# A change to a kernel

A Trainium2 kernel in raw Bass. Each change is traced through the code before it is run; then its result is given, and at the end why.

## The inputs

From the reference program:

~~~python
D_MODEL = 1024
BATCH = 1
SEQ = 128
DEPTH = 1
DEC_BATCH = 1
DEC_SEQ = 256
PAST_LEN = 128
GRID_W = 64
GLA_HEADS = 4
GLA_DK = 128
GLA_DV = 256
GLA_QK = GLA_HEADS * GLA_DK
GLA_VW = GLA_HEADS * GLA_DV
GLA_RANK = 16
GLA_TAU = 16.0
CHUNK = 64
DIFF_HEADS = 8
DIFF_DH = 64
DIFF_QK = DIFF_HEADS * 2 * DIFF_DH
DIFF_VW = DIFF_HEADS * 2 * DIFF_DH
Q_BLOCK = 128
ROPE_BASE = 10000.0
ROPE_AXIS_DIM = DIFF_DH // 2
N_EXPERTS = 16
EXPERT_FF = 2816
CAPACITY_FACTOR = 2
EPS = 1e-6
IN_SIZES = (GLA_QK, GLA_QK, GLA_VW, GLA_VW, GLA_RANK, GLA_RANK, DIFF_QK, DIFF_QK, DIFF_VW, D_MODEL, D_MODEL)
IN_WIDTH = 2 * GLA_QK + 2 * GLA_VW + 2 * GLA_RANK + 2 * DIFF_QK + DIFF_VW + 2 * D_MODEL
kernel_name = 'hybrid_gla_diffattn_ec_dit_step'
~~~

The reference program's inputs, by name, type and shape:

~~~text
x_prompt: float32 [1, 128, 1024]
x_sample: float32 [1, 256, 1024]
cache_diff_k: float32 [1, 1, 128, 8, 2, 64]
cache_diff_v: float32 [1, 1, 128, 8, 128]
state_gla_fwd: float32 [1, 1, 4, 128, 256]
state_gla_bwd: float32 [1, 1, 4, 128, 256]
c: float32 [1, 1024]
c_ctx: float32 [1024]
w_mod: float32 [1, 1024, 6144]
b_mod: float32 [1, 6144]
w_in: float32 [1, 1024, 8224]
w_alpha_f: float32 [1, 16, 512]
b_alpha_f: float32 [1, 512]
w_alpha_b: float32 [1, 16, 512]
b_alpha_b: float32 [1, 512]
gla_norm_g: float32 [1, 256]
w_proj_a: float32 [1, 1024, 1024]
lambda_q1: float32 [1, 64]
lambda_k1: float32 [1, 64]
lambda_q2: float32 [1, 64]
lambda_k2: float32 [1, 64]
subln_g: float32 [1, 128]
w_proj_b: float32 [1, 1024, 1024]
w_out: float32 [1, 1024, 1024]
ln1_g: float32 [1, 1024]
ln1_b: float32 [1, 1024]
w_router: float32 [1, 1024, 16]
w_exp_gate: float32 [1, 16, 1024, 2816]
w_exp_up: float32 [1, 16, 1024, 2816]
w_exp_down: float32 [1, 16, 2816, 1024]
ln2_g: float32 [1, 1024]
ln2_b: float32 [1, 1024]
~~~

## The kernel

This version passes the check below. Parts that the changes do not touch are left out, as marked.

~~~python
from collections import namedtuple
from contextlib import ExitStack
import numpy as np
import concourse.bass as bass
from concourse import mybir
ALU = mybir.AluOpType
ACT = mybir.ActivationFunctionType
AX = mybir.AxisListType
F32 = mybir.dt.float32
I32 = mybir.dt.int32
U32 = mybir.dt.uint32
F32R = mybir.dt.float32r
P = 128
D = 1024
KT = D // P
SEQ, DEC, PAST = 128, 256, 128
T = (SEQ + DEC) // P
NT = T * P
BANK = 512
GRID_W = 64
GH, DK, DV, RANK, CHUNK = 4, 128, 256, 16, 64
NCH = NT // CHUNK
GLA_TAU = 16.0
AH, DH = 8, 64
NKEY = NT + PAST
LAM_INIT = 0.8 - 0.6
ROPE_HALF = DH // 4
NE, FF = 16, 2816
CAP_C, CAP_L = 2 * SEQ // NE, 2 * DEC // NE
SLOT = 64
LAT0, CTX0, END0 = 0, CAP_L, CAP_L + CAP_C
# ... lines 32 to 37 left out
ORDER = (1, 2, 0)
WCHUNKS = [("in", c0 + h * BANK) for c0, n in ((C_QA, 1), (C_KA, 1), (C_VA, 2), (C_QD, 2), (C_KD, 2), (C_VD, 2), (C_RA, 2),
# ... lines 40 to 49 left out
JOBS = []
# ... lines 51 to 59 left out
WO_ORDER = [(0, 0), (1, 0), (0, 1), (1, 1), (2, 0), (2, 1)]
# ... lines 61 to 71 left out
J_QD = _in_jobs("qd", C_QD, "a")
J_KD = _in_jobs("kd", C_KD, "a")
# ... lines 74 to 80 left out
J_WO = _out_jobs("wo", "out", WO_ORDER)
def copied_before(j, engine):
    return sum(1 for job in JOBS[:j] if job.engine == engine)
def first_job_of(chunk):
    return min(j for j, job in enumerate(JOBS) if job.chunk == chunk)
def last_job_of(chunk):
    return max(j for j, job in enumerate(JOBS) if job.chunk == chunk)
GLA_ITEMS = [(h, s) for h in range(GH) for s in range(2)]
GLA_TILES = {0: [0], 1: [1, 2]}
GLA_UPD = {0: [(0, 0), (0, 1), (1, 1), (1, 0)], 1: [(0, 2), (0, 3), (0, 4), (1, 5), (1, 4), (1, 3)]}
ATT_ITEMS = [(t, h) for t in range(T) for h in range(AH)]
F_HT, F_QT, F_KT, F_OA, F_OD = ((KT * f, KT) for f in range(5))
# ... lines 93 to 99 stand in the diff
    _at += _n
SM_N = _at
def host_constants():
    pos = np.arange(DEC)
# ... lines 104 to 120 left out
HALF = FF // 2
FCH = [(0, 4), (4, 8), (8, 11)]
UNIT = T * D
WS0 = RING - WSLOTS * KT * BANK
def trunk_layer(nc, x_prompt, x_sample, cache_k, cache_v, st_f, st_b, c, c_ctx, w_mod, b_mod, w_in,
                w_alpha_f, b_alpha_f, w_alpha_b, b_alpha_b, gla_g, w_pa, lq1, lk1, lq2, lk2, sub_g, w_pb,
# ... lines 127 to 133 stand in the diff
            return ctx.enter_context(nc.sbuf_tensor(name, shape, dt))
        def sem(name):
            return ctx.enter_context(nc.semaphore(name))
        def cols(t):
            return t.rearrange("p (k n) -> p k n", n=NT)
        with ExitStack() as parts:
            parts.enter_context(nc.sbuf_tensor("below_parts", [P, 2 * UNIT], F32))
            oaT_high, odT_high, oaT_low = (cols(parts.enter_context(nc.sbuf_tensor(n, [P, UNIT], F32R))[:])
                                           for n in ("oaT_high", "odT_high", "oaT_low"))
            parts.enter_context(nc.sbuf_tensor("below_slots", [P, WS0 - 5 * UNIT], F32))
            slots_r = [parts.enter_context(nc.sbuf_tensor(f"slot{i}_parts", [P, KT * BANK], F32R)) for i in range(WSLOTS)]
# ... lines 145 to 150 stand in the diff
        km = sb("km", [P, 2 * P], I32)
        cT = sb("cT", [P, KT, 32])
        sm = sb("sm", [P, SM_N])
        banks = ctx.enter_context(nc.psum_tensor("banks", [P, 8, BANK], F32))
        ident = kf[:, 0:P]
        ropec = kf[:, P:P + 64].rearrange("p (t a i) -> p t a i", t=2, a=2)
        ropes = kf[:, P + 64:P + 128].rearrange("p (t a i) -> p t a i", t=2, a=2)
        iota_c = kf[:, P + 128:P + 128 + T]
        def s(name, a=0, b=None):
            lo, hi = SM[name]
            return sm[:, lo + a:(lo + b if b is not None else hi)]
# ... lines 162 to 167 left out
        A, B, C = reg(0, UNIT), reg(UNIT, UNIT), reg(2 * UNIT, UNIT)
# ... lines 169 to 172 left out
        x_r, xn = rows(X[:]), rows(O2[:])
# ... lines 174 to 197 left out
        SV = [B[:, i * 1536:(i + 1) * 1536].rearrange("p (u v) -> p u v", v=DV) for i in range(2)]
# ... lines 199 to 203 left out
        vc = reg(7168, D)
        kc = reg(8192, D)
        rope_tmps = [A[:, 1024 + i * 256:1280 + i * 256] for i in range(4)]
        pp = [[Dm[:, (i * 4 + q) * 384:(i * 4 + q + 1) * 384] for q in range(4)] for i in range(2)]
        o_d = rows(O3[:])
        ra, ga, gb = rows(E), rows(O4[:]), rows(reg(0, UNIT))
# ... lines 210 to 216 stand in the diff
        sh2b = O2[:, D:3 * D].rearrange("p (g d) -> p g d", g=2)
        sc2b = O3[:, 0:2 * D].rearrange("p (g d) -> p g d", g=2)
# ... lines 219 to 229 stand in the diff
        idxT, gateT = H[:, 704:720], H[:, 720:736]
        slot_bc = H[:, 1024:1024 + NE * SLOT].rearrange("p (e s) -> p e s", e=NE)
# ... lines 232 to 244 stand in the diff
            r = GLA_UPD[q][u][1] % 2
            n = sum(1 for w, ch in GLA_UPD[q][:u] if ch % 2 == r)
# ... lines 247 to 288 left out
        tb_out = [sem("even_batches_copied"), sem("odd_batches_copied")]
# ... lines 290 to 321 left out
        od_rs = sem("att_norms")
        od_g = sem("att_normalised")
# ... lines 324 to 331 stand in the diff
        rt_exp = sem("router_exps")
# ... lines 333 to 340 stand in the diff
        land_u = [sem(f"up_quarter{i}_loaded") for i in range(4)]
        land_d = [sem(f"down_group{i}_loaded") for i in range(4)]
        gate_used = sem("gate_quarters_used")
# ... lines 344 to 354 stand in the diff
        hid_done = sem("hidden_ready")
# ... lines 356 to 367 left out
        def wait_job_copied(eng, j):
            who = JOBS[j].engine
            eng.wait_ge(job_out[who], copied_before(j, who) + 1)
# ... lines 371 to 376 left out
        def w_chunk(n):
            kind, c0 = WCHUNKS[n]
# ... lines 379 to 394 left out
        def _(sp):
# ... lines 396 to 410 left out
            def load_pieces(i0, i1):
                for i in range(i0, i1):
# ... lines 413 to 415 left out
                    sp.dma_start(piece[i % 2], w_mod[0, k * P:(k + 1) * P, 2 * D * (b + 1):2 * D * (b + 2)]).then_inc(ld_piece[i % 2], 16)
# ... lines 417 to 428 left out
            sp.dma_start(x_r[:, 0, :], x_prompt[0]).then_inc(ld_x2, 16)
            sp.dma_start(x_r[:, 1:3, :], x_sample[0].rearrange("(t p) d -> p t d", p=P)).then_inc(ld_x2, 16)
# ... lines 431 to 434 left out
            def down(e, g):
                a, b = DOWN_GROUPS[g]
                sp.dma_start(reg(DOWN0 + 2 * a * D, 2 * (b - a) * D).rearrange("p (i d) -> p i d", d=D),
# ... lines 438 to 444 stand in the diff
                if q >= 2:
# ... lines 446 to 463 left out
            for t in range(T):
                sp.wait_ge(f_ready, t + 1)
                dst = y_prompt[0] if t == 0 else y_sample[0, (t - 1) * P:t * P, :]
# ... lines 467 to 471 left out
        def _(pool):
# ... lines 473 to 514 left out
            for t in range(T):
                v = o_d[:, t, :].rearrange("p (h v) -> p h v", h=AH)
                pool.tensor_tensor(v, v, s("eb", AH * t, AH * t + AH)[:, :, None].to_broadcast((P, AH, P)), ALU.mult).then_inc(od_g, 1)
# ... lines 518 to 520 left out
            for g in range(2):
                pool.dma_start(g1b[:, g, :], mods[g, 2:3].to_broadcast((P, D))).then_inc(bc_loaded, 16)
                pool.dma_start(sc2b[:, g, :], mods[g, 4:5].to_broadcast((P, D))).then_inc(bc_loaded, 16)
            pool.dma_start(l1g, ln1_g.to_broadcast((P, D))).then_inc(bc_loaded, 16)
            pool.dma_start(wr, w_router[0].rearrange("(k p) e -> p k e", p=P)).then_inc(bc_loaded, 16)
            pool.dma_start(iota_r, k_r[1:2].to_broadcast((P, NT))).then_inc(bc_loaded, 16)
            pool.wait_ge(job_done, J_PB[-1] + 1)
            for g in range(2):
                pool.dma_start(sh2b[:, g, :], mods[g, 3:4].to_broadcast((P, D))).then_inc(bc_loaded, 16)
# ... lines 530 to 547 stand in the diff
        def _(pe):
            turned = [0]
            def batch(srcs):
                b = turned[0]
                if b >= 2:
                    pe.wait_ge(tb_out[b % 2], (b - 2) // 2 + 1)
                for i, src in enumerate(srcs):
                    x = pe.transpose(banks[:, 2 + b % 2, i * P:(i + 1) * P], src, ident)
                x.then_inc(tb_done, 1)
                turned[0] += 1
            def job(j, k0=0, k1=KT):
                kind, chunk, i, _, _ = JOBS[j]
# ... lines 560 to 573 left out
                else:
# ... lines 575 to 577 left out
                    last = j == last_job_of(chunk)
                    terms = [("lo", "hi"), ("hi", "hi"), ("hi", "lo")] if last else [("hi", "hi"), ("hi", "lo"), ("lo", "hi")]
                    for n, (wp, ap) in enumerate(terms):
                        w, a = (w_hi if wp == "hi" else w_lo), (a_hi if ap == "hi" else a_lo)
                        for k in range(k0, k1):
# ... lines 583 to 586 left out
                            if kind in o_split and n == 0 and k % 2 == 0:
                                pe.wait_ge(o_split[kind], k // 2 + 1)
# ... lines 589 to 595 stand in the diff
                        if last and n == 0 and k1 == KT:
# ... lines 597 to 767 left out
            for k in range(KT):
                batch([o_d[:, t, k * P:(k + 1) * P] for t in range(T)])
                job(J_GB[3], k, k + 1)
            for j in J_GB[4:]:
# ... lines 772 to 798 stand in the diff
            turn_tile(merged, 2)
            wait_tile(pe, F_M, 1)
            job(J_WO[1])
            job(J_WO[2])
# ... lines 803 to 846 stand in the diff
                        w4 = reg(((4 * m + q) % 6) * QUARTER, QUARTER).rearrange("p (k m w) -> p k w m", k=2, w=2)
                        for kk in range(2):
                            k = 2 * q + kk
# ... lines 850 to 856 stand in the diff
                for b, (i0, i1) in enumerate(FCH):
                    for i in range(i0, i1):
                        x = pe.transpose(banks[:, b, (i - i0) * P:(i - i0 + 1) * P], hid_cols[:, i, :], ident)
                    x.then_inc(hidt_done, 1)
                if last:
                    rows_so_far(range(3, 6))
                pe.wait_ge(hidt_cp, e * 3 + 3)
                wd = reg(DOWN0, FF // P * D).rearrange("p (i w d) -> p i w d", w=2, d=D)
                for g, (i0, i1) in enumerate(DOWN_GROUPS):
                    if last and g == 1:
                        rows_so_far(range(3))
                    pe.wait_ge(land_d[g], e * 16 + 16)
                    for i in range(i0, i1):
                        for dc in range(2):
                            for w in range(2):
                                x = pe.matmul(banks[64 * w:64 * w + 64, 6 + dc, :], hidT[:, i, 64 * w:64 * w + 64],
                                              wd[:, i, w, dc * BANK:(dc + 1) * BANK], start=(i == 0), stop=(i == FT - 1))
# ... lines 874 to 876 left out
                for t in range(T):
# ... lines 878 to 884 stand in the diff
            eng.wait_ge(tb_done, b + 1)
        def family_copies(eng, f, copy, parity, beside=None):
            for k in range(parity, KT, 2):
                wait_turned(eng, f[0] + k)
                copy(k, banks[:, 2 + k % 2, :]).then_inc(tb_out[parity], 1)
                if beside:
                    beside(k)
        def tile_copy(eng, f, n, dst, copy, parity):
            t = ORDER[n]
            wait_turned(eng, f[0] + 2 * n + parity)
            copy(dst[:, 4 * parity:4 * parity + 4, t * P:(t + 1) * P],
                 banks[:, 2 + parity, :].rearrange("p (k n) -> p k n", n=P)).then_inc(tb_out[parity], 1)
        @block.scalar
        def _(act):
            steps = [0]
            def link(x):
                steps[0] += 1
                x.then_inc(a_chain, 1)
                act.wait_ge(a_chain, steps[0])
            def cp(out, in_, scale=1.0):
                return act.activation(out, in_, ACT.Copy, scale=scale)
            def job_copy(j):
                kind, chunk, i, half, who = JOBS[j]
                assert who == "a"
                act.wait_ge(job_done, j + 1)
                b = banks[:, j % 2, :]
                if kind == "qa":
                    x = cp(qkT[:, 0, i, :], b[:, 0:NT], DK ** -0.5)
                else:
                    dst = {"va": va, "qd": qd, "kd": kd, "vd": vd, "ra": ra, "ga": ga, "gb": gb}[kind]
                    if kind == "ga":
                        act.wait_ge(kv_stored, 32)
                    if kind == "kd":
                        act.wait_ge(mod_stored, 16 * 8)
                    x = act.activation(dst[:, i, half * BANK:(half + 1) * BANK], b,
                                       ACT.Sigmoid if kind == "gb" else ACT.Copy)
                x.then_inc(job_out["a"], 1)
# ... lines 922 to 930 left out
            act.activation(s("std"), s("mv").rearrange("p (t w) -> p t w", w=2)[:, :, 1], ACT.Sqrt,
                           bias=s("eps")).then_inc(ln_std, 1)
# ... lines 933 to 1011 left out
            def exps(i):
# ... lines 1013 to 1017 left out
                for q in range(2):
                    m = 2 * (i % 2) + q
                    act.activation(pp[i % 2][q][:, 0:nk], banks[:, 2 + m, 0:nk], ACT.Exp, scale=DH ** -0.5,
                                   bias=s("nb", m, m + 1), accum_out=s("sum", m, m + 1)).then_inc(att_e, 1)
# ... lines 1022 to 1052 left out
            act.activation(O4[:], O4[:], ACT.Sigmoid).then_inc(gates_on, 1)
# ... lines 1054 to 1057 left out
            def merged_high(n):
                t = ORDER[n]
                for parity in range(2):
                    wait_turned(act, F_M[0] + 2 * n + parity)
                    cp(mT_high[:, 4 * parity:4 * parity + 4, t * P:(t + 1) * P],
                       banks[:, 2 + parity, :].rearrange("p (k n) -> p k n", n=P)).then_inc(mt_high, 1)
# ... lines 1064 to 1067 left out
            def router_exps(n):
                t = ORDER[n]
                act.wait_ge(rt_max, n + 1)
                act.activation(aff[:, t, :], banks[:, 4 + t, 0:NE], ACT.Exp, bias=rst[:, 3 + t:4 + t],
# ... lines 1072 to 1104 stand in the diff
                for b, (i0, i1) in enumerate(FCH):
# ... lines 1106 to 1111 stand in the diff
        @block.vector
        def _(dve):
            steps = [0]
            def note(x):
                steps[0] += 1
                return x.then_inc(v_chain, 1)
            def settle():
                dve.wait_ge(v_chain, steps[0])
# ... lines 1120 to 1136 stand in the diff
                assert who == "v"
                dve.wait_ge(job_done, j + 1)
                b = banks[:, j % 2, :]
                cs = slice(half * BANK, (half + 1) * BANK)
                g = min(i, 1)
                if kind == "ka":
                    x = dve.tensor_copy(qkT[:, 1, i, :], b[:, 0:NT])
                elif kind == "ab":
                    x = dve.tensor_copy(abT, b[:, 0:NT])
                elif kind == "al":
                    if i == 0:
                        dve.wait_ge(ld_small, 160)
                    x = dve.tensor_scalar(LG4[:, i // GH, i % GH, :], b[:, 0:NT], s("balpha", i, i + 1), None, ALU.add)
                elif kind == "pa":
                    x = dve.tensor_tensor(merged[:, i, cs], b, ga[:, i, cs], ALU.mult)
                elif kind == "pb":
                    link(dve.tensor_tensor(pbtmp, b, gb[:, i, cs], ALU.mult))
                    x = dve.tensor_tensor(merged[:, i, cs], merged[:, i, cs], pbtmp, ALU.add)
                elif kind == "wo":
                    link(dve.tensor_tensor(wotmp, b, g1b[:, g, cs], ALU.mult))
                    x = dve.scalar_tensor_tensor(out=x_r[:, i, cs], in0=x_r[:, i, cs], scalar=ALPHA, in1=wotmp,
                                                 op0=ALU.mult, op1=ALU.add)
                else:
                    if kind == "ga":
                        dve.wait_ge(kv_stored, 32)
                    dst = {"vd": vd, "ra": ra, "ga": ga}[kind]
                    x = dve.tensor_copy(dst[:, i, cs], b)
                x.then_inc(job_out["v"], 1)
                if kind in ("pb", "wo"):
                    dve.wait_ge(job_out["v"], copied_before(j, "v") + 1)
# ... lines 1167 to 1177 left out
                dve.tensor_scalar(xn[:, t, :], x_r[:, t, :], s("mv", 2 * t, 2 * t + 1), s("rstd", t, t + 1),
                                  ALU.subtract, ALU.mult).then_inc(xn_ready, 1)
# ... lines 1180 to 1184 left out
            dve.tensor_copy(s("sh1").rearrange("p (j i g) -> p i j g", j=2, g=2), mt[:, :, 0:2, 0:2]).then_inc(mod_ready, 1)
            dve.tensor_scalar(s("sc1").rearrange("p (j i g) -> p i j g", j=2, g=2), mt[:, :, 2:4, 0:2], 1.0, None,
                              ALU.add).then_inc(mod_ready, 1)
# ... lines 1188 to 1336 left out
            def difference(i):
# ... lines 1338 to 1340 left out
                p0, p1, pd, _ = (x[:, 0:nk] for x in pp[i % 2])
# ... lines 1342 to 1367 left out
            def split_columns(kind, k):
                src, high, low = {"pa": (oaT, oaT_high, oaT_low), "pb": (odT, odT_high, odT_low)}[kind]
# ... lines 1370 to 1373 left out
                dve.tensor_tensor(low[:, k:k + 2, :], src[:, k:k + 2, :], high[:, k:k + 2, :].bitcast(F32),
                                  ALU.subtract).then_inc(o_split[kind], 1)
# ... lines 1376 to 1389 left out
            def merged_low(n):
                t = ORDER[n]
# ... lines 1392 to 1398 stand in the diff
                if 0 < n < T:
# ... lines 1400 to 1407 stand in the diff
            dve.wait_ge(ld_x2, 32)
            for g in range(2):
                note(dve.tensor_scalar(sc2b[:, g, :], sc2b[:, g, :], 1.0, None, ALU.add))
# ... lines 1411 to 1418 stand in the diff
                link(dve.reciprocal(rst[:, 9 + t:10 + t], rst[:, 6 + t:7 + t]))
                dve.tensor_scalar(aff[:, t, :], aff[:, t, :], rst[:, 9 + t:10 + t], None, ALU.mult).then_inc(rt_aff, 1)
            def layer_norms(n):
# ... lines 1422 to 1451 stand in the diff
            job_copy(J_WO[2])
# ... lines 1453 to 1499 stand in the diff
                    dve.wait_ge(silu_done, e * 3 + b + 1)
                    dve.tensor_tensor(hid[:, i0 * P:i1 * P], hid[:, i0 * P:i1 * P], banks[:, 3 + b, 0:(i1 - i0) * P],
                                      ALU.mult).then_inc(hid_done, 1)
                dve.wait_ge(down_used, e * 4 + 4)
                for dc in range(2):
                    cs = slice(dc * BANK, (dc + 1) * BANK)
                    dve.tensor_tensor(yrow[:, cs], banks[:, 6 + dc, :], g2s[:, cs], ALU.mult).then_inc(y_cp, 1)
                if last:
                    return
                for t in range(T):
                    for dc in range(2):
                        n = 2 * t + dc
# ... lines 1512 to 1524 stand in the diff
                stats(t, sums).then_inc(f_var, 1)
# ... lines 1526 to 1549 left out
~~~

## The check

Each version is built for the chip and then run in the instruction-level simulator with its race detector on. The run must end, and the outputs must be finite and agree with the reference within bounds. A version can fail by a data race, a semaphore race, a deadlock, NaN or inf, wrong values, a read of memory that it has not written, or a refusal by the build. The simulator fills memory that was never written with NaN and refuses most reads of bytes that still belong to an earlier tile.

## Change 1, to the kernel above

~~~diff
--- before.py
+++ after.py
@@ -93,7 +93,7 @@
 F_M, F_H2 = ((5 * KT + 2 * T * f, 2 * T) for f in range(2))
 SM = {}
 _at = 0
-for _name, _n in (("sc1", 16), ("sh1", 16), ("bn", 36), ("mv", 6), ("std", 3), ("rstd", 3), ("eps", 1), ("one", 1),
+for _name, _n in (("sc1", 16), ("sh1", 16), ("bn", 36), ("mv", 6), ("std", 3), ("rstd", 3), ("nmr", 3), ("eps", 1), ("one", 1),
                   ("eb", 48), ("balpha", 8), ("gla_g", 2), ("sub_g", 1), ("dots", 2), ("edots", 2),
                   ("nlam", 1), ("mx", 4), ("nb", 4), ("sum", 4), ("rs", 4), ("msa", 12), ("rsa", 12)):
     SM[_name] = (_at, _at + _n)
@@ -127,7 +127,6 @@
                 w_out, ln1_g, ln1_b, w_router, w_gate, w_up, w_down, ln2_g, ln2_b, k_f, k_m, k_r,
                 y_prompt, y_sample, new_k, new_v, new_f, new_b):
     mods = nc.dram_tensor("mods", (2, 6, D), F32, kind="Internal").ap()
-    slot_tokens = nc.dram_tensor("slot_tokens", (NE, SLOT), F32, kind="Internal").ap()
     with ExitStack() as ctx:
         ctx.enter_context(nc.allow_non_contiguous_dma(reason="a few short vectors, one value per partition"))
         def sb(name, shape, dt=F32):
@@ -145,6 +144,8 @@
             X_r, H_r = (parts.enter_context(nc.sbuf_tensor(n, [P, UNIT], F32R)) for n in ("X_parts", "H_parts"))
             parts.enter_context(nc.sbuf_tensor("below_O2", [P, UNIT], F32))
             odT_low = cols(parts.enter_context(nc.sbuf_tensor("odT_low", [P, UNIT], F32R))[:])
+            parts.enter_context(nc.sbuf_tensor("below_O4", [P, UNIT], F32))
+            O4_r = parts.enter_context(nc.sbuf_tensor("O4_parts", [P, UNIT], F32R))
         ring = sb("ring", [P, RING])
         X, H, O1, O2, O3, O4 = (sb(n, [P, UNIT]) for n in ("X", "H", "O1", "O2", "O3", "O4"))
         kf = sb("kf", [P, CF_N])
@@ -210,7 +211,7 @@
         merged = rows(reg(UNIT, UNIT))
         oaT, odT = cols(E), cols(O2[:])
         pbtmp = spare[:, 2 * BANK:3 * BANK]
-        mT_high, mT_low = cols(H_r[:]), oaT_low
+        mT_high, mT_low = cols(H_r[:]), O4_r[:].rearrange("p (t k n) -> p k t n", t=T, n=P)
         wotmp = reg(WS0 - BANK, BANK)
         g1b = O1[:, 0:2 * D].rearrange("p (g d) -> p g d", g=2)
         l1g, l1b = O1[:, 2 * D:3 * D], O2[:, 0:D]
@@ -219,11 +220,11 @@
         wr = O3[:, 2 * D:2 * D + KT * NE].rearrange("p (k e) -> p k e", k=KT)
         iota_r = O3[:, 2560:2560 + NT]
         h2 = rows(O4[:])
+        lat_probs, context_probs = banks[0:NE, 7, 0:DEC], banks[0:NE, 5, 0:SEQ]
         h2T = cols(H[:])
         r0 = 2 * D + KT * NE
         aff = O3[:, r0:r0 + T * NE].rearrange("p (t e) -> p t e", t=T)
         rst = O3[:, r0 + 48:r0 + 64]
-        affT = O1[0:NE, D:D + NT]
         slots = O1[0:NE, D + 384:D + 512]
         gates = O1[0:NE, D + 512:D + 640]
         idxu = O1[0:NE, D + 640:D + 704].bitcast(U32)
@@ -232,13 +233,10 @@
         g2s, l2g, l2b = (O1[:, i * D:(i + 1) * D] for i in range(3))
         hid = O2[:, 0:HALF]
         hidT = O2[:, HALF:2 * HALF].rearrange("p (i n) -> p i n", n=P)
-        sel = O2[:, 2 * HALF:2 * HALF + T * SLOT].rearrange("p (t s) -> p t s", t=T)
-        xe = O3[:, 0:BANK]
-        xe_cols = xe.rearrange("p (n k) -> p k n", k=4)
+        sel = O2[:, 2 * HALF:2 * HALF + T * CAP_L].rearrange("p (t s) -> p t s", t=T)
         hid_cols = hid.rearrange("p (n i) -> p i n", i=FT)
-        def h2_half(t, w):
-            return h2[:, t, :].rearrange("p (n w k) -> p w n k", w=2, k=4)[:, w]
-        xeT = O3[:, BANK:2 * BANK].rearrange("p (i n) -> p i n", n=P)
+        h2_cols = O4[:].rearrange("p (t n k) -> p t k n", t=T, k=KT)
+        xeT = O3[:, BANK:2 * BANK].rearrange("p (k s) -> p k s", k=KT)
         yrow = O3[:, 2 * BANK:4 * BANK]
         selT = O3[:, 4 * BANK:4 * BANK + NT]
         def gla_up(q, u):
@@ -324,8 +322,10 @@
         bc_loaded = sem("broadcast_rows_loaded")
         x1_var = [sem("x1_variances"), sem("h2_variances")]
         x1_std = [sem("x1_deviations"), sem("h2_deviations")]
-        h2_part = sem("h2_scaled_by_vector")
+        x1_ready = sem("x1_and_its_norms")
         h2_norm = sem("h2_normalised_by_scalar")
+        h2_scaled = sem("h2_halves_scaled")
+        x_scaled = sem("x_scaled")
         h2_ready = [sem(f"h2_tile{n}_ready") for n in range(T)]
         rt_log = sem("router_logits")
         rt_max = sem("router_neg_max")
@@ -333,8 +333,11 @@
         rt_aff = sem("router_probs")
         rt_tr = sem("router_probs_turned")
         rt_slots = sem("slots_ready")
-        rt_stored = sem("slots_stored")
-        rt_bc = sem("slots_broadcast")
+        rt_lat = sem("latent_slots_ready")
+        rt_ctx = sem("context_slots_ready")
+        rt_first = sem("first_slots_broadcast")
+        rt_all = sem("slots_broadcast")
+        rt_bc = sem("slots_broadcast_copied")
         rt_tt = sem("slots_turned")
         rt_cols = sem("slot_columns_ready")
         land_g = [sem(f"gate_quarter{i}_loaded") for i in range(4)]
@@ -344,11 +347,7 @@
         up_used = sem("up_quarters_used")
         down_used = sem("down_groups_used")
         sel_ready = sem("selection_ready")
-        sel0_rows = sem("first_selection_rows")
-        sel0_turned = sem("first_selection_turned")
         selT_ready = sem("combination_ready")
-        xe_done = sem("expert_rows_done")
-        xe_cp = sem("expert_rows_copied")
         xet_done = sem("expert_columns_done")
         xet_cp = sem("expert_columns_copied")
         silu_done = sem("gate_silu")
@@ -438,7 +437,7 @@
                              w_down[0][e].rearrange("(p i) d -> p i d", p=P)[:, 2 * a:2 * b, :]).then_inc(land_d[g], 16)
             wait_family(sp, F_M)
             for q in range(4):
-                if q == 2:
+                if q == 3:
                     wait_job_copied(sp, J_WO[-1])
                 sp.dma_start(quarter(q), gate_up(0, 0, q)).then_inc(land_g[q], 16)
             for q in range(4):
@@ -530,18 +529,17 @@
             pool.dma_start(l1b, ln1_b.to_broadcast((P, D))).then_inc(bc_loaded, 16)
             for n in range(2):
                 t = ORDER[n]
-                if n == 0:
-                    pool.wait_ge(bc_loaded, 160)
+                g = min(t, 1)
                 pool.wait_ge(h2_norm, n + 1)
-                pool.tensor_tensor(h2[:, t, :], h2[:, t, :], sh2b[:, min(t, 1), :], ALU.add).then_inc(h2_ready[n], 1)
+                for w in range(2):
+                    cs = slice(w * BANK, (w + 1) * BANK)
+                    pool.tensor_tensor(h2[:, t, cs], h2[:, t, cs], sc2b[:, g, cs], ALU.mult).then_inc(h2_scaled, 1)
+                    pool.wait_ge(h2_scaled, 2 * n + w + 1)
+                    pool.tensor_tensor(h2[:, t, cs], h2[:, t, cs], sh2b[:, g, cs], ALU.add).then_inc(h2_ready[n], 1)
             wait_job_copied(pool, J_WO[-1])
             for p0, g in ((0, 1), (CAP_L, 0), (SLOT, 1), (SLOT + CAP_L, 0)):
                 pool.dma_start(g2s[p0:p0 + 32], mods[g, 5:6].to_broadcast((32, D))).then_inc(ld_g2, 16)
-            pool.wait_ge(rt_slots, 1)
-            pool.dma_start(slot_tokens, slots[:, 0:SLOT]).then_inc(rt_stored, 16)
-            pool.wait_ge(rt_stored, 16)
-            pool.dma_start(slot_bc, slot_tokens.rearrange("e s -> (e s)")[None].to_broadcast((P, NE * SLOT))).then_inc(rt_bc, 16)
-            pool.wait_ge(rt_tt, 1)
+            pool.wait_ge(rt_all, 1)
             pool.dma_start(l2g, ln2_g.to_broadcast((P, D))).then_inc(ld_end, 16)
             pool.dma_start(l2b, ln2_b.to_broadcast((P, D))).then_inc(ld_end, 16)
         @block.tensor
@@ -589,7 +587,9 @@
                             if j == J_QA[0]:
                                 pe.wait_ge(h_high if ap == "hi" else h_low, k // 2 + 1)
                             flags = dict(start=(n == 0 and k == 0), stop=(n == 2 and k == KT - 1))
-                            if kind in ("qa", "ka"):
+                            if kind == "wo" and ap == "lo":
+                                x = pe.matmul(out, a[:, k, i, :], w[:, k, :], **flags)
+                            elif kind in ("qa", "ka"):
                                 x = pe.matmul(out[:, 0:NT], w[:, k, i * P:(i + 1) * P], a[:, k, :], **flags)
                             else:
                                 x = pe.matmul(out, a[:, k, i * P:(i + 1) * P], w[:, k, :], **flags)
@@ -772,27 +772,32 @@
                 job(j)
             for j in J_PA:
                 job(j)
+            def turn_half(src, n, b):
+                t = ORDER[n]
+                batch([src[:, t, k * P:(k + 1) * P] for k in range(4 * b, 4 * b + 4)])
             def turn_tile(src, n):
-                t = ORDER[n]
                 for b in range(2):
-                    batch([src[:, t, k * P:(k + 1) * P] for k in range(4 * b, 4 * b + 4)])
+                    turn_half(src, n, b)
             for n, j in enumerate(J_PB):
                 job(j)
                 if n > T:
                     wait_job_copied(pe, J_PB[n - 1])
                     turn_tile(merged, n - T - 1)
-            def logits(n):
+            def logits(n, b):
                 t = ORDER[n]
-                for k in range(KT):
-                    if k % 4 == 0:
-                        pe.wait_ge(tb_out[k // 4], F_H2[0] // 2 + n + 1)
+                pe.wait_ge(tb_out[b], F_H2[0] // 2 + n + 1)
+                for k in range(4 * b, 4 * b + 4):
                     x = pe.matmul(banks[:, 4 + t, 0:NE], h2T[:, k, t * P:(t + 1) * P], wr[:, k, :],
                                   start=(k == 0), stop=(k == KT - 1))
-                x.then_inc(rt_log, 1)
+                if b:
+                    x.then_inc(rt_log, 1)
             def turn_probs(n):
                 t = ORDER[n]
                 pe.wait_ge(rt_aff, n + 1)
-                pe.transpose(banks[0:NE, 4 + t, 0:P], aff[:, t, :], ident).then_inc(rt_tr, 1)
+                pe.transpose(lat_probs[:, (t - 1) * P:t * P] if t else context_probs, aff[:, t, :], ident).then_inc(rt_tr, 1)
+            def keep_busy(n):
+                for _ in range(n):
+                    pe.matmul(banks[:, 0, 0:256], ident, kf[:, 0:256], start=True, stop=True)
             wait_tile(pe, F_M, 0)
             job(J_WO[0])
             wait_job_copied(pe, J_PB[-1])
@@ -803,44 +808,63 @@
             job(J_WO[3])
             wait_tile(pe, F_M, 2)
             job(J_WO[4])
-            pe.wait_ge(h2_ready[0], 1)
+            job(J_WO[5])
+            pe.wait_ge(h2_ready[0], 2)
             turn_tile(h2, 0)
-            job(J_WO[5])
-            logits(0)
-            pe.wait_ge(h2_ready[1], 1)
-            turn_tile(h2, 1)
-            turn_probs(0)
-            logits(1)
-            pe.wait_ge(h2_ready[2], 1)
-            turn_tile(h2, 2)
+            for b in range(2):
+                logits(0, b)
+            for n in (1, 2):
+                for b in range(2):
+                    pe.wait_ge(h2_ready[n], b + 1)
+                    turn_half(h2, n, b)
+                    if n == 2 and b:
+                        turn_probs(0)
+                    logits(n, b)
             turn_probs(1)
-            logits(2)
             turn_probs(2)
+            wait_job_copied(pe, J_WO[-1])
+            keep_busy(8)
+            def one_expert(e):
+                return ident[0:NE, e:e + 1].to_broadcast((NE, P))
+            def gather(e, t, start, stop):
+                s0 = LAT0 if t else CTX0
+                for k in range(KT):
+                    x = pe.matmul(banks[:, 6 + k // 4, k % 4 * SLOT + s0:k % 4 * SLOT + s0 + CAP_L], h2_cols[:, t, k, :], sel[:, t, :],
+                                  start=start, stop=stop, skip_group_check=True)
+                return x
+            pe.wait_ge(rt_lat, 1)
+            pe.matmul(banks[:, 1, 0:CAP_L], one_expert(0), slots[:, 0:CAP_L], start=True, stop=True).then_inc(rt_first, 1)
+            pe.wait_ge(sel_ready, 2)
+            for t in (1, 2):
+                gather(0, t, t == 1, t == 2)
+            keep_busy(2)
+            pe.wait_ge(rt_ctx, 1)
+            pe.matmul(banks[:, 1, CAP_L:SLOT], one_expert(0), slots[:, CAP_L:SLOT], start=True, stop=True).then_inc(rt_first, 1)
+            pe.wait_ge(sel_ready, 3)
+            gather(0, 0, True, True).then_inc(xet_done, 1)
             pe.wait_ge(rt_slots, 2)
-            pe.transpose(banks[:, 7, 0:NE], slots, ident[0:NE, 0:NE])
-            pe.transpose(banks[:, 7, NE:2 * NE], gates, ident[0:NE, 0:NE]).then_inc(rt_tt, 1)
-            pe.wait_ge(sel0_rows, 1)
-            for t in range(T):
-                x = pe.transpose(banks[:, 6, t * SLOT:(t + 1) * SLOT], selT[0:SLOT, t * P:(t + 1) * P], ident[0:SLOT, 0:SLOT])
-            x.then_inc(sel0_turned, 1)
+            pe.transpose(banks[:, 4, 0:NE], slots, ident[0:NE, 0:NE])
+            pe.transpose(banks[:, 4, NE:2 * NE], gates, ident[0:NE, 0:NE]).then_inc(rt_tt, 1)
+            for e in range(NE):
+                x = pe.matmul(banks[:, 2 + e // 8, e % 8 * SLOT:(e % 8 + 1) * SLOT], one_expert(e), slots[:, 0:SLOT], start=True, stop=True)
+            x.then_inc(rt_all, 1)
+            pe.wait_ge(rt_bc, 2)
             def rows_so_far(ns):
                 for n in ns:
                     t, dc = divmod(n, 2)
                     pe.matmul(banks[:, n, :], ident, x_r[:, t, dc * BANK:(dc + 1) * BANK],
                               start=True, stop=False, skip_group_check=True)
-            def expert(e, last=False):
-                pe.wait_ge(sel_ready, e * T + T)
+            def expert(e, first=False, last=False):
+                if not first:
+                    pe.wait_ge(sel_ready, e * T + T)
+                    for k in range(KT):
+                        for t in (1, 2, 0):
+                            s0 = LAT0 if t else CTX0
+                            x = pe.matmul(banks[:, 6 + k // 4, k % 4 * SLOT + s0:k % 4 * SLOT + s0 + CAP_L], h2_cols[:, t, k, :], sel[:, t, :],
+                                          start=(t != 2), stop=(t != 1))
+                    x.then_inc(xet_done, 1)
+                pe.wait_ge(xet_cp, 2 * e + 2)
                 pe.wait_ge(acc_done, e * 6 + 6)
-                for t in range(T):
-                    for w in range(2):
-                        x = pe.matmul(banks[64 * w:64 * w + 64, 3, :], sel[:, t, :], h2_half(t, w),
-                                      start=(t == 0), stop=(t == T - 1))
-                x.then_inc(xe_done, 1)
-                pe.wait_ge(xe_cp, e + 1)
-                for i in range(4):
-                    x = pe.transpose(banks[:, 4, i * P:(i + 1) * P], xe_cols[:, i, :], ident)
-                x.then_inc(xet_done, 1)
-                pe.wait_ge(xet_cp, e + 1)
                 for m, (land, used) in enumerate(((land_g, gate_used), (land_u, up_used))):
                     for q in range(4):
                         pe.wait_ge(land[q], e * 16 + 16)
@@ -850,7 +874,7 @@
                             for b, (i0, i1) in enumerate(FCH):
                                 for w in range(2):
                                     x = pe.matmul(banks[64 * w:64 * w + 64, 3 * m + b, 0:(i1 - i0) * P],
-                                                  xeT[:, k % 4, 64 * (k // 4):64 * (k // 4) + 64],
+                                                  xeT[:, k, :],
                                                   w4[:, kk, w, i0 * P:i1 * P], start=(k == 0), stop=(k == KT - 1))
                         x.then_inc(used, 1)
                 pe.wait_ge(hid_done, e * 3 + 3)
@@ -878,7 +902,8 @@
                     for dc in range(2):
                         pe.matmul(banks[:, 2 * t + dc, :], selT[:, t * P:(t + 1) * P], yrow[:, dc * BANK:(dc + 1) * BANK],
                                   start=not last, stop=True, skip_group_check=last).then_inc(comb_done, 1)
-            with pe.Fori(0, NE - 1) as e:
+            expert(0, first=True)
+            with pe.Fori(1, NE - 1) as e:
                 expert(e)
             expert(NE - 1, last=True)
         def wait_turned(eng, b):
@@ -1072,33 +1097,40 @@
                                accum_out=rst[:, 6 + t:7 + t]).then_inc(rt_exp, 1)
             def times_alpha(n):
                 t = ORDER[n]
-                act.wait_ge(h2_ready[n], 1)
                 act.activation(x_r[:, t, :], x_r[:, t, :], ACT.Copy, scale=ALPHA).then_inc(acc_done, 2)
             def x1_dev(n, m):
                 t = ORDER[n]
                 act.wait_ge(x1_var[m], n + 1)
                 act.activation(s("std", t, t + 1), s("mv", 2 * t + 1, 2 * t + 2), ACT.Sqrt, bias=s("eps")).then_inc(x1_std[m], 1)
             for n in range(2):
+                t = ORDER[n]
                 x1_dev(n, 0)
                 x1_dev(n, 1)
-                t = ORDER[n]
-                act.wait_ge(h2_part, n + 1)
-                act.activation(h2[:, t, :], h2[:, t, :], ACT.Copy, scale=s("rstd", t, t + 1)).then_inc(h2_norm, 1)
-                if n:
-                    times_alpha(0)
-                    router_exps(0)
-                for parity in range(2):
-                    tile_copy(act, F_H2, n, h2T, cp, parity)
+                act.wait_ge(x1_ready, n + 1)
+                act.activation(h2[:, t, :], x_r[:, t, :], ACT.Identity, scale=s("rstd", t, t + 1),
+                               bias=s("nmr", t, t + 1)).then_inc(h2_norm, 1)
+            for parity in range(2):
+                tile_copy(act, F_H2, 0, h2T, cp, parity)
             x1_dev(2, 0)
+            tile_copy(act, F_H2, 1, h2T, cp, 0)
             x1_dev(2, 1)
+            tile_copy(act, F_H2, 1, h2T, cp, 1)
+            router_exps(0)
+            for parity in range(2):
+                tile_copy(act, F_H2, 2, h2T, cp, parity)
+            router_exps(1)
+            router_exps(2)
+            act.wait_ge(h2_norm, 2)
+            times_alpha(0)
             times_alpha(1)
-            router_exps(1)
-            tile_copy(act, F_H2, 2, h2T, cp, 0)
-            router_exps(2)
+            act.wait_ge(h2_ready[2], 2)
             times_alpha(2)
-            with act.Fori(0, NE) as e:
-                act.wait_ge(xe_done, e + 1)
-                act.activation(xe, banks[:, 3, :], ACT.Copy).then_inc(xe_cp, 1)
+            act.wait_ge(xet_done, 1)
+            cp(xeT[:, 0:4, :], banks[:, 6, 0:4 * SLOT].rearrange("p (k s) -> p k s", s=SLOT)).then_inc(xet_cp, 1)
+            act.wait_ge(rt_all, 1)
+            for w in range(2):
+                cp(slot_bc[:, 8 * w:8 * w + 8, :], banks[:, 2 + w, :].rearrange("p (e s) -> p e s", s=SLOT)).then_inc(rt_bc, 1)
+            def expert(e):
                 act.wait_ge(gate_used, e * 4 + 4)
                 for b, (i0, i1) in enumerate(FCH):
                     act.activation(hid[:, i0 * P:i1 * P], banks[:, b, 0:(i1 - i0) * P], ACT.Silu).then_inc(silu_done, 1)
@@ -1106,6 +1138,11 @@
                     act.wait_ge(hidt_done, e * 3 + b + 1)
                     act.activation(hidT[:, i0:i1, :], banks[:, b, 0:(i1 - i0) * P].rearrange("p (i n) -> p i n", n=P),
                                    ACT.Copy).then_inc(hidt_cp, 1)
+            expert(0)
+            with act.Fori(1, NE) as e:
+                act.wait_ge(xet_done, e + 1)
+                act.activation(xeT[:, 0:4, :], banks[:, 6, 0:4 * SLOT].rearrange("p (k s) -> p k s", s=SLOT), ACT.Copy).then_inc(xet_cp, 1)
+                expert(e)
             for t in range(T):
                 act.wait_ge(f_var, t + 1)
                 act.activation(s("std", t, t + 1), s("mv", 2 * t + 1, 2 * t + 2), ACT.Sqrt, bias=s("eps")).then_inc(f_std, 1)
@@ -1120,17 +1157,21 @@
             def link(x):
                 note(x)
                 settle()
-            def stats(t, src=x_r):
+            def half_stats(t, w, src=x_r):
                 bn = s("bn").rearrange("p (t w n) -> p t w n", t=T, n=6)
-                for w in range(2):
-                    note(dve.bn_stats(bn[:, t, w, :], src[:, t, w * BANK:(w + 1) * BANK]))
+                note(dve.bn_stats(bn[:, t, w, :], src[:, t, w * BANK:(w + 1) * BANK]))
+            def stats(t, src=x_r, ws=(0, 1)):
+                bn = s("bn").rearrange("p (t w n) -> p t w n", t=T, n=6)
+                for w in ws:
+                    half_stats(t, w, src)
                 settle()
                 return dve.bn_aggr(s("mv", 2 * t, 2 * t + 2), bn[:, t].rearrange("p w n -> p (w n)"))
-            def affine(dst, t, g, b, src=x_r):
+            def rstd(t):
                 link(dve.reciprocal(s("rstd", t, t + 1), s("std", t, t + 1)))
-                link(dve.scalar_tensor_tensor(out=dst[:, t, :], in0=src[:, t, :], scalar=s("mv", 2 * t, 2 * t + 1), in1=g,
+            def affine(dst, t, g, b, src=x_r, cs=slice(0, D)):
+                link(dve.scalar_tensor_tensor(out=dst[:, t, cs], in0=src[:, t, cs], scalar=s("mv", 2 * t, 2 * t + 1), in1=g[:, cs],
                                               op0=ALU.subtract, op1=ALU.mult))
-                return dve.scalar_tensor_tensor(out=dst[:, t, :], in0=dst[:, t, :], scalar=s("rstd", t, t + 1), in1=b,
+                return dve.scalar_tensor_tensor(out=dst[:, t, cs], in0=dst[:, t, cs], scalar=s("rstd", t, t + 1), in1=b[:, cs],
                                                 op0=ALU.mult, op1=ALU.add)
             def job_copy(j):
                 kind, chunk, i, half, who = JOBS[j]
@@ -1392,7 +1433,7 @@
                 for parity in range(2):
                     dve.wait_ge(mt_high, 2 * n + parity + 1)
                     ks = slice(4 * parity, 4 * parity + 4)
-                    dve.tensor_tensor(mT_low[:, ks, t * P:(t + 1) * P], banks[:, 2 + parity, :].rearrange("p (k n) -> p k n", n=P),
+                    dve.tensor_tensor(mT_low[:, ks, t, :], banks[:, 2 + parity, :].rearrange("p (k n) -> p k n", n=P),
                                       mT_high[:, ks, t * P:(t + 1) * P].bitcast(F32), ALU.subtract).then_inc(tb_out[parity], 1)
             for n, j in enumerate(J_PB):
                 job_copy(j)
@@ -1400,8 +1441,8 @@
                     split(19, KT // 2 * (n - 1), KT // 2 * n)
                 if T <= n < T + 2:
                     split(20, KT // 2 * (n - T), KT // 2 * (n - T + 1))
-            merged_low(0)
-            merged_low(1)
+                if n > T:
+                    merged_low(n - T - 1)
             for k in range(0, KT, 2):
                 split(21, k, k + 2)
             dve.wait_ge(bc_loaded, 160)
@@ -1411,8 +1452,7 @@
             def softmax_max(n):
                 t = ORDER[n]
                 dve.wait_ge(rt_log, n + 1)
-                link(dve.tensor_reduce(rst[:, t:t + 1], banks[:, 4 + t, 0:NE], AX.X, ALU.max))
-                dve.tensor_scalar(rst[:, 3 + t:4 + t], rst[:, t:t + 1], -1.0, None, ALU.mult).then_inc(rt_max, 1)
+                dve.tensor_reduce(rst[:, 3 + t:4 + t], banks[:, 4 + t, 0:NE], AX.X, ALU.max, negate=True).then_inc(rt_max, 1)
             def softmax_scale(n):
                 t = ORDER[n]
                 dve.wait_ge(rt_exp, n + 1)
@@ -1422,30 +1462,20 @@
                 t = ORDER[n]
                 stats(t).then_inc(x1_var[0], 1)
                 dve.wait_ge(x1_std[0], n + 1)
+                rstd(t)
                 link(affine(x_r, t, l1g, l1b))
                 stats(t).then_inc(x1_var[1], 1)
-                if n == 2:
-                    softmax_max(1)
                 dve.wait_ge(x1_std[1], n + 1)
-                g = min(t, 1)
-                if n == 2:
-                    affine(h2, t, sc2b[:, g, :], sh2b[:, g, :]).then_inc(h2_ready[n], 1)
-                    return
-                link(dve.reciprocal(s("rstd", t, t + 1), s("std", t, t + 1)))
-                dve.scalar_tensor_tensor(out=h2[:, t, :], in0=x_r[:, t, :], scalar=s("mv", 2 * t, 2 * t + 1),
-                                         in1=sc2b[:, g, :], op0=ALU.subtract, op1=ALU.mult).then_inc(h2_part, 1)
-            def turned_probs(n):
-                t = ORDER[n]
-                dve.wait_ge(rt_tr, n + 1)
-                link(dve.tensor_copy(affT[:, t * P:(t + 1) * P], banks[0:NE, 4 + t, 0:P]))
-            def best(a, b, s0, cap):
-                for r in range(cap // 8):
-                    v = gates[:, s0 + 8 * r:s0 + 8 * r + 8]
-                    link(dve.max(v, affT[:, a:b]))
-                    note(dve.max_index(idxu[:, s0 + 8 * r:s0 + 8 * r + 8], v, affT[:, a:b]))
-                    if r < cap // 8 - 1:
-                        settle()
-                        link(dve.match_replace(affT[:, a:b], v, affT[:, a:b], -1.0))
+                rstd(t)
+                dve.tensor_scalar(s("nmr", t, t + 1), s("mv", 2 * t, 2 * t + 1), s("rstd", t, t + 1), -1.0,
+                                  ALU.mult, ALU.mult).then_inc(x1_ready, 1)
+            def best(probs, s0, r, rounds):
+                v = gates[:, s0 + 8 * r:s0 + 8 * r + 8]
+                link(dve.max(v, probs))
+                note(dve.max_index(idxu[:, s0 + 8 * r:s0 + 8 * r + 8], v, probs))
+                settle()
+                if r < rounds - 1:
+                    link(dve.match_replace(probs, v, probs, -1.0))
             job_copy(J_WO[0])
             job_copy(J_WO[1])
             merged_low(2)
@@ -1453,47 +1483,71 @@
             layer_norms(0)
             job_copy(J_WO[3])
             layer_norms(1)
-            job_copy(J_WO[4])
-            softmax_max(0)
-            softmax_scale(0)
-            job_copy(J_WO[5])
-            layer_norms(2)
-            softmax_scale(1)
-            tile_copy(dve, F_H2, 2, h2T, dve.tensor_copy, 1)
             note(dve.memset(slots, -1.0))
             note(dve.memset(gates, 0.0))
-            turned_probs(0)
-            turned_probs(1)
-            best(SEQ, NT, LAT0, CAP_L)
+            t = ORDER[2]
+            job_copy(J_WO[4])
+            half_stats(t, 0)
+            job_copy(J_WO[5])
+            stats(t, ws=(1,)).then_inc(x1_var[0], 1)
+            dve.wait_ge(x1_std[0], 3)
+            rstd(t)
+            link(affine(x_r, t, l1g, l1b))
+            stats(t).then_inc(x1_var[1], 1)
+            softmax_max(0)
+            dve.wait_ge(x1_std[1], 3)
+            rstd(t)
+            g = min(t, 1)
+            for w in range(2):
+                affine(h2, t, sc2b[:, g, :], sh2b[:, g, :], cs=slice(w * BANK, (w + 1) * BANK)).then_inc(h2_ready[2], 1)
+            softmax_scale(0)
+            softmax_max(1)
+            softmax_scale(1)
+            dve.wait_ge(rt_tr, 2)
+            best(lat_probs, LAT0, 0, CAP_L // 8)
             softmax_max(2)
+            best(lat_probs, LAT0, 1, CAP_L // 8)
             softmax_scale(2)
-            turned_probs(2)
-            best(0, SEQ, CTX0, CAP_C)
-            settle()
-            note(dve.tensor_scalar(slots[:, LAT0:LAT0 + CAP_L], idxu[:, LAT0:LAT0 + CAP_L], float(SEQ), None, ALU.add))
-            link(dve.tensor_copy(slots[:, CTX0:CTX0 + CAP_C], idxu[:, CTX0:CTX0 + CAP_C]))
+            best(lat_probs, LAT0, 2, CAP_L // 8)
+            best(lat_probs, LAT0, 3, CAP_L // 8)
+            dve.tensor_scalar(slots[:, LAT0:LAT0 + CAP_L], idxu[:, LAT0:LAT0 + CAP_L], float(SEQ), None, ALU.add).then_inc(rt_lat, 1)
+            dve.wait_ge(rt_tr, 3)
+            best(context_probs, CTX0, 0, CAP_C // 8)
+            def first_selection(t):
+                s0 = LAT0 if t else CTX0
+                dve.tensor_scalar(sel[:, t, :], banks[:, 1, s0:s0 + CAP_L], iota_c[:, t:t + 1], None, ALU.is_equal).then_inc(sel_ready, 1)
+            dve.wait_ge(rt_first, 1)
+            first_selection(1)
+            first_selection(2)
+            best(context_probs, CTX0, 1, CAP_C // 8)
+            dve.tensor_copy(slots[:, CTX0:CTX0 + CAP_C], idxu[:, CTX0:CTX0 + CAP_C]).then_inc(rt_ctx, 1)
+            dve.wait_ge(rt_first, 2)
+            first_selection(0)
+            dve.wait_ge(rt_lat, 1)
+            dve.wait_ge(rt_ctx, 1)
             dve.tensor_copy(slots[:, SLOT:2 * SLOT], slots[:, 0:SLOT]).then_inc(rt_slots, 1)
             dve.tensor_copy(gates[:, SLOT:2 * SLOT], gates[:, 0:SLOT]).then_inc(rt_slots, 1)
+            dve.wait_ge(xet_done, 1)
+            dve.tensor_copy(xeT[:, 4:8, :], banks[:, 7, 0:4 * SLOT].rearrange("p (k s) -> p k s", s=SLOT)).then_inc(xet_cp, 1)
             dve.wait_ge(rt_tt, 1)
-            dve.tensor_copy(idxT, banks[:, 7, 0:NE]).then_inc(rt_cols, 1)
-            dve.tensor_copy(gateT, banks[:, 7, NE:2 * NE]).then_inc(rt_cols, 1)
+            dve.tensor_copy(idxT, banks[:, 4, 0:NE]).then_inc(rt_cols, 1)
+            dve.tensor_copy(gateT, banks[:, 4, NE:2 * NE]).then_inc(rt_cols, 1)
             dve.wait_ge(rt_cols, 2)
-            dve.tensor_scalar(selT, iota_r, idxT[:, 0:1], None, ALU.is_equal).then_inc(sel0_rows, 1)
-            dve.wait_ge(sel0_turned, 1)
-            dve.tensor_copy(sel, banks[:, 6, 0:T * SLOT].rearrange("p (t s) -> p t s", t=T)).then_inc(sel_ready, T)
             dve.wait_ge(ld_g2, 64)
             dve.wait_ge(acc_done, 6)
             def at(e):
                 return slice(e, e + 1) if isinstance(e, int) else bass.ds(e, 1)
-            def expert(e, last=False):
+            def expert(e, first=False, last=False):
+                if not first:
+                    dve.wait_ge(xet_done, e + 1)
+                    dve.tensor_copy(xeT[:, 4:8, :], banks[:, 7, 0:4 * SLOT].rearrange("p (k s) -> p k s", s=SLOT)).then_inc(xet_cp, 1)
                 dve.tensor_scalar(selT, iota_r, idxT[:, at(e)], gateT[:, at(e)],
                                   ALU.is_equal, ALU.mult).then_inc(selT_ready, 1)
-                dve.wait_ge(xet_done, e + 1)
-                dve.tensor_copy(xeT, banks[:, 4, :].rearrange("p (i n) -> p i n", n=P)).then_inc(xet_cp, 1)
                 if not last:
-                    dve.wait_ge(rt_bc, 16)
-                    for t in range(T):
-                        dve.tensor_scalar(sel[:, t, :], slot_bc[:, at(e + 1), :].rearrange("p e s -> p (e s)"),
+                    dve.wait_ge(rt_bc, 2)
+                    for t in (1, 2, 0):
+                        s0 = LAT0 if t else CTX0
+                        dve.tensor_scalar(sel[:, t, :], slot_bc[:, at(e + 1), s0:s0 + CAP_L].rearrange("p e s -> p (e s)"),
                                           iota_c[:, t:t + 1], None, ALU.is_equal).then_inc(sel_ready, 1)
                 dve.wait_ge(up_used, e * 4 + 4)
                 for b, (i0, i1) in enumerate(FCH):
@@ -1512,13 +1566,15 @@
                         dve.wait_ge(comb_done, e * 6 + n + 1)
                         dst = x_r[:, t, dc * BANK:(dc + 1) * BANK]
                         dve.tensor_tensor(dst, dst, banks[:, n, :], ALU.add).then_inc(acc_done, 1)
-            with dve.Fori(0, NE - 1) as e:
+            expert(0, first=True)
+            with dve.Fori(1, NE - 1) as e:
                 expert(e)
             expert(NE - 1, last=True)
             sums = banks[:, 0:2 * T, :].rearrange("p (t w) n -> p t (w n)", t=T)
             dve.wait_ge(ld_end, 32)
             def final(t):
                 dve.wait_ge(f_std, t + 1)
+                rstd(t)
                 affine(x_r, t, l2g, l2b, sums).then_inc(f_ready, 1)
             for t in range(T):
                 dve.wait_ge(comb_done, 6 * (NE - 1) + 2 * t + 2)
~~~

### Trace

1. The hunks, in order.
   - SM gains `nmr`, 3 columns.
   - `slot_tokens` in DRAM goes.
   - `O4_r` aliases O4. `mT_low` moves from `oaT_low` to O4, tile-major.
   - `lat_probs` is bank 7 and `context_probs` is bank 5. `affT`, `xe` and `h2_half` go. `sel` shrinks to 3×32 and `xeT` becomes 8×64.
   - Semaphores are renamed; new are `x1_ready`, `h2_scaled`, `x_scaled`, `rt_lat`, `rt_ctx`, `rt_first` and `rt_all`.
   - SP loads gate quarter 2 before the last `wo` copy.
   - Pool scales and shifts h2 in halves.
   - PE: `wo` low operand index, half-tile turns, `keep_busy`, the split `gather` into banks 6 and 7, slot broadcasts into banks 1 to 3, and expert 0 peeled.
   - ACT and DVE are reordered to match. DVE takes top-k straight from PSUM and builds expert 0's selection in parts.

2. `mT_low` on O4. O4 holds `ga`, which the `pa` copies read. Can `merged_low(0)` overwrite a live gate? It runs after `job_copy` for n=4 and writes tile 1, columns 1024..2047. PE turns tile 1 only after `wait_job_copied(pe, J_PB[n - 1])` with n=4, so J_PB[3]. The `pa` copies, with their reads of `ga`, come before the `pb` copies on DVE, behind `wait_job_copied(dve, J_PA[-1])`, and the later tile follows at n=5. The `rows(O4[:])` tile and the new view cover the same 1024 columns. The job list is left out, but `turn_tile` already needs both halves of that tile.

3. h2 also lies in O4. ACT writes h2 tile 1 after `x1_ready` 1, which follows the copies J_WO[0] and J_WO[2], the two jobs of that tile under `WO_ORDER`. Only those jobs read `mT_low[:, k, 1, :]`. The tile-major layout keeps tiles 2 and 0 apart. This closes.

4. Quarter 2. From `w4`, QUARTER = 2·2·1408 = 5632, so quarter 2 spans 11264..16895. It overlaps the old `oaT_low` (12288..15359), which `wo` no longer reads, and `odT_high` (9216..12287), finished before the F_M turns. The next line at risk is `wotmp = reg(WS0 - BANK, BANK)`. RING's definition is left out, so its margin cannot be computed from printed lines.

5. Early memsets of `slots` and `gates`, O1 columns 1408..1663, inside g1b's group 1 (1024..2047). Are J_WO[4] and J_WO[5] still to read it? They are tile ORDER[2] = 0, so `g = min(i, 1)` = 0 and they read columns 0..1023. Closed. `l2g` later overwrites the same columns after `rt_all`, behind PE's transposes and broadcasts of `slots` and `gates`.

6. x_r hazards. `times_alpha(0)` and `(1)` follow `act.wait_ge(h2_norm, 2)`, so ACT's reads are complete; DVE's `stats` reads settled before `x1_ready`. `times_alpha(2)` waits `h2_ready[2]` 2, after both `affine` halves. Closed.

7. Pool chain. For n=0, w=0 and 1, `h2_scaled` is awaited at 1 and 2; for n=1 at 3 and 4. The removed `bc_loaded` 160 wait is still reached through DVE's `dve.wait_ge(bc_loaded, 160)` ahead of `x1_ready` and `h2_norm`. Sound.

8. Is there a cycle around the router? DVE does `softmax_max(0)` after `x1_var[1]` reaches 3. It needs `rt_log` 1, which needs ACT's two tile-0 copies, placed before `x1_dev(2, 0)`. ACT's `router_exps(0)` needs `rt_max` 1, already issued. PE's `turn_probs(0)` needs `rt_aff` 1, which needs `rt_exp` 1, ahead of ACT's third-tile copies. No cycle.

9. PSUM sharing. `lat_probs` in bank 7 is filled by turns 0 and 1; DVE waits `rt_tr` 2. `context_probs` in bank 5 replaces tile 1's logits, read before `rt_aff` 1. Gather writes bank 6 (tile 2's logits, read before `rt_aff` 2) and bank 7 after `rt_lat` 1, which follows the last `best(lat_probs, ...)`. Bank 1's second write follows `sel_ready` 2, so DVE has read the first half. Transposes into bank 4 come after tile 0's logits were consumed. No collision.

10. Written bits in `gather`. Expert 0 runs `for t in (1, 2): gather(0, t, t == 1, t == 2)`, with the k loop inside. Eight outputs share two banks: k=0..3 in bank 6 at columns 0, 64, 128 and 192, each 32 wide and on all four quadrants. Does k=1's start disturb k=0's group?
    - t=1, k=0: start sets the bits of columns 0..31.
    - t=1, k=1: start clears the whole bank's bits and sets 64..95.
    - t=1, k=2 clears again and sets 128..159; k=3 clears again and leaves only 192..223 set.
    - t=2, k=0, `start=False`: the bits of 0..31 are clear, so this overwrites tile 1's part. The same holds for k=1 and k=2. Only k=3 adds.

    The Trainium skill, on PSUM, gives this rule: `first_mm` clears `has_written` over the whole 2 KiB bank in the written quadrants, and a flagless matmul onto a clear bit overwrites. Bank 7 behaves alike for k=4..7. The data stays finite and no hardware error is raised; `skip_group_check=True` silences the builder's group check.

11. Does anything later restore the lost sums? `gather(0, 0, True, True)` writes columns s0=32 onward of each 64, not the latent columns. `keep_busy(2)` touches bank 0 only. ACT then copies `banks[:, 6, 0:4 * SLOT]` and DVE copies bank 7 into `xeT`. A latent slot whose token lies in tile 1 has a one in `sel[:, 1, :]` and zeros in `sel[:, 2, :]`. Its features for k=0, 1, 2, 4, 5 and 6 become zero, and only k=3 and 7 survive. `expert(0, first=True)` skips the rebuilding loop.

12. The loop form for comparison, e=1, 8 and 15: k is outer and t runs (1, 2, 0) inside, with `start=(t != 2)`. At each k, t=1 starts and t=2 adds before any other start in the bank; t=0 then starts on disjoint, finished columns. These experts gather correctly. The fault is confined to expert 0.

13. Remaining counts. `xet_cp` gets one increment each from ACT and DVE, and PE waits 2e+2: 2, 18 and 32 for e=0, 8 and 15. `sel_ready` reaches 3 before expert 0's context gather and 3e+3 per later expert. For e≥1 the `sel` overwrite follows `xet_done` e+1. `slot_bc` is in H after the logits reads, since `rt_all` is later on PE. Bank 3 is reused only after `rt_bc` 2. These hold.

14. Weighing. No earlier race, cycle or illegal operand appears in the printed lines. Step 10 is certain on every schedule: it follows from PE order alone. Tile 1 has 128 of the 256 latent tokens, so expert 0's 32 latent slots should include several of them. Their expert input loses three quarters of its features, and `selT` adds the wrong rows into `y_sample`. The forecast is finite wrong values; the remaining doubt is whether one expert's error exceeds the bounds.

Verdict before the run: it gives wrong values (chance of passing: 6 in 100).

### Result

The version failed with a data race.

~~~text
PsumBankConflict: PSUM bank conflict (core 0): PE WRITE(banks) and the earlier DVE READ(banks) both use PSUM bank 4, partitions 0-31, and nothing orders them: the earlier instruction is DVE instruction #678 and engine PE is only synchronized with DVE instructions through #676.
Prior Instruction I-7334 : DVE TensorCopy out=[dt.float32@H_set+720:[[3072, 128], [1, 16]]] in=[dt.float32@banks_set+2064:[[4096, 128], [1, 16]]]  update:S[slot_columns_ready]++1
Current Instruction I-4811 :  PE Matmult out=[dt.float32@banks_set+2048:[[4096, 64], [1, 512]]] in=[dt.float32@ring_set+23552:[[33792, 128], [2, 512]], dt.float32@O3_set+512:[[3072, 128], [1, 64]]] start_tensor_calc=True stop_tensor_calc=False tile_size=(128, 64) tile_position=(0, 0) 
~~~

## Trying a fix

The message sets DVE's read of `banks_set+2064`, the `gateT` copy from bank 4, against PE's write at `banks_set+2048`. That write is expert 0's first `up` matmul with m=1, b=1, hence bank 3 + 1 = 4. The change moved the slot transposes from bank 7 to bank 4 and dropped the DVE copy of `xeT` that followed `gateT`. DVE's `xet_cp` increment now precedes the `idxT` and `gateT` copies; `rt_bc` counts ACT only and `acc_done` was raised by ACT. Step 9 checked only the transposes' own write. PE must wait for `rt_cols` 2; before `rt_bc`'s wait it covers both copies once. Separately, step 10's cleared bits would spoil expert 0; the latent terms must be adjacent per column block, as in the later experts' loop.

~~~diff
--- before.py
+++ after.py
@@ -827,20 +827,20 @@
             def one_expert(e):
                 return ident[0:NE, e:e + 1].to_broadcast((NE, P))
-            def gather(e, t, start, stop):
-                s0 = LAT0 if t else CTX0
+            def gather(ts):
                 for k in range(KT):
-                    x = pe.matmul(banks[:, 6 + k // 4, k % 4 * SLOT + s0:k % 4 * SLOT + s0 + CAP_L], h2_cols[:, t, k, :], sel[:, t, :],
-                                  start=start, stop=stop, skip_group_check=True)
+                    for t in ts:
+                        s0 = LAT0 if t else CTX0
+                        x = pe.matmul(banks[:, 6 + k // 4, k % 4 * SLOT + s0:k % 4 * SLOT + s0 + CAP_L], h2_cols[:, t, k, :], sel[:, t, :],
+                                      start=(t == ts[0]), stop=(t == ts[-1]), skip_group_check=True)
                 return x
             pe.wait_ge(rt_lat, 1)
             pe.matmul(banks[:, 1, 0:CAP_L], one_expert(0), slots[:, 0:CAP_L], start=True, stop=True).then_inc(rt_first, 1)
             pe.wait_ge(sel_ready, 2)
-            for t in (1, 2):
-                gather(0, t, t == 1, t == 2)
+            gather((1, 2))
             keep_busy(2)
             pe.wait_ge(rt_ctx, 1)
             pe.matmul(banks[:, 1, CAP_L:SLOT], one_expert(0), slots[:, CAP_L:SLOT], start=True, stop=True).then_inc(rt_first, 1)
             pe.wait_ge(sel_ready, 3)
-            gather(0, 0, True, True).then_inc(xet_done, 1)
+            gather((0,)).then_inc(xet_done, 1)
             pe.wait_ge(rt_slots, 2)
             pe.transpose(banks[:, 4, 0:NE], slots, ident[0:NE, 0:NE])
@@ -849,4 +849,5 @@
                 x = pe.matmul(banks[:, 2 + e // 8, e % 8 * SLOT:(e % 8 + 1) * SLOT], one_expert(e), slots[:, 0:SLOT], start=True, stop=True)
             x.then_inc(rt_all, 1)
+            pe.wait_ge(rt_cols, 2)
             pe.wait_ge(rt_bc, 2)
             def rows_so_far(ns):
~~~

Both bank 4 copies complete before PE reaches expert 0's `up` matmuls. No cycle arises: DVE's copies need `xet_done` 1 and `rt_tt` 1, both raised earlier on PE, and `rt_cols` never passes 2. With t inside k, each latent block's second term follows its first before another start clears the bank. The context starts touch only finished sums. A further unordered access in left-out lines, or in later experts, remains the main risk. Chance of passing: 82 in 100.

The patched version passed the check.

The pass confirms that the `rt_cols` wait orders both bank 4 copies before the next write, which cures the race. It gives up a possible overlap: the gate matmuls use banks 0 to 2 and need no such wait, so it could stand between m=0 and m=1. The regrouped gather fits step 10's rule, but neither hunk was tested alone, and the patched version was not run on a chip.

## Why change 1 failed

The rule is the Trainium skill's on PSUM: two engines that touch the same bank and the same 32-partition quadrant need an order between them, whichever columns they use. Before the change, `pe.wait_ge(sel0_rows, 1)` stood behind DVE's `rt_cols` wait, and so did the old `xet_cp`, so PE could not run ahead of the column copies.

An overlap on a chip would raise an error or corrupt gates, but 48 gate matmuls stand between, so whether it would occur is unclear (not run).

The trace in hindsight. Step 9 went wrong: "Transposes into bank 4 come after tile 0's logits were consumed. No collision." It checked the transposes against earlier users of the bank, and did not check the DVE reads that follow against the next writer. Step 13 looked at bank 3's reuse and passed over bank 4. Step 14's "No earlier race" inherits the gap. Step 4 also says that `odT_high` was finished before the F_M turns. In fact the last `pb` job, which reads it, is issued after the first tile's turn. Its conclusion rests instead on `wait_family(sp, F_M)`, whose body is left out: the last tile of that family is turned only after `wait_job_copied(pe, J_PB[-1])`.

The fault of step 10 is not refuted: by the skill's `first_mm` rule, the t-outer order loses tile 1's sums for six of eight k. The race stopped the first run before any output was compared, so the forecast of wrong values was never tested. The patched version does not have this order: `gather((1, 2))` with t inside k finishes both tiles of one k before the next start. Its pass does not show what the old order alone would have given.

To carry over. When a setup read from PSUM moves to a bank that the main computation reuses, check the read against the next write there, and count which instruction of the reading engine the writer's last wait reaches. When a handshake such as `sel0_rows` is removed, list the earlier reads it also ordered.
